# A change to a kernel

A Trainium2 kernel in raw Bass. Each change is traced through the code before it is run; then its result is given, and at the end why.

## The inputs

From the reference program:

~~~python
D_MODEL = 1024
BATCH = 1
SEQ = 512
DEPTH = 1
GMLP_WIDTH = 512
GMLP_GROUPS = 4
GMLP_GROUP_DIM = GMLP_WIDTH // GMLP_GROUPS
CHUNK = 128
ATTN_PATTERNS = ((128, 1), (512, 4), (2048, 16))
N_ATTN_GROUPS = len(ATTN_PATTERNS)
HEADS_PER_GROUP = 4
HEAD_DIM = 128
ATTN_GROUP_WIDTH = HEADS_PER_GROUP * HEAD_DIM
ATTN_WIDTH = N_ATTN_GROUPS * ATTN_GROUP_WIDTH
ROPE_DIM = HEAD_DIM // 4
ROPE_THETA = 500000.0
N_BRANCHES = 2
D_FF = 4 * D_MODEL
D_IN = 2 * GMLP_WIDTH + 3 * ATTN_WIDTH + N_BRANCHES * D_MODEL
NORM_EPS = 1e-6
MASK_VALUE = -1e30
DEPTH_2 = 2
CHUNK_2 = 64
N_MIXERS = 4
N_A = len(range(0, DEPTH_2, N_MIXERS))
N_B = len(range(1, DEPTH_2, N_MIXERS))
N_C = len(range(2, DEPTH_2, N_MIXERS))
N_D = len(range(3, DEPTH_2, N_MIXERS))
EPS = 1e-6
Q_BLOCK = 128
MLA_HEADS = 16
MLA_NOPE = 64
MLA_ROPE = 32
MLA_QK = MLA_NOPE + MLA_ROPE
MLA_V = 64
MLA_Q_RANK = 384
MLA_KV_RANK = 256
ROPE_BASE = 10000.0
ML_HEADS = 4
ML_QK = D_MODEL // 8
ML_V = D_MODEL // 4
def setup_inputs(seed=0):
    out = dict(first_inputs(seed))
    for name, value in second_inputs(seed + 1).items():
        if name != "x":
            out[name + "_2"] = value
    return out
def setup_inputs(seed=0):
    import zlib
    import numpy as np
    out = dict(_drawn_inputs(seed))
    spreads = {}
    factors = {'b_gate': 8.0,
     'ln_v_bias': 4.227,
     'norm_mix_2': 4.472,
     'norm_ffn_2': 3.105,
     'mla_q_norm_2': 8.0,
     'mla_kv_norm_2': 8.0,
     'mla_q_gain_2': 8.0,
     'mla_k_gain_2': 8.0,
     'mlstm_head_norm_2': 8.0}
    for name, (base, spread) in spreads.items():
        noise = np.random.default_rng([zlib.crc32(name.encode()), seed]).standard_normal(out[name].shape)
        drawn = base * np.exp(spread * noise) if base else spread * noise
        out[name] = __import__('jax').numpy.asarray(drawn.astype(out[name].dtype))
    for name, factor in factors.items():
        out[name] = (out[name] * factor).astype(out[name].dtype)
    return out
~~~

## The kernel

This version passes the check below. Parts that the changes do not touch are left out, as marked.

~~~python
from contextlib import ExitStack
import concourse.bass as bass
from concourse import mybir
P = 128
S = 512
D = 1024
NT = S // P
KD = D // P
UC = 2048
GW = 512
NG = 3
NH = 4
# ... lines 13 to 18 left out
LH, LQK, LV = 4, 128, 256
# ... lines 20 to 32 left out
class Count:
    def __init__(self, handle):
        self.sem, self.base = handle, 0
    def at(self, n):
        return self.base + n
    def passed(self, n):
        self.base += n
    def copy(self):
        c = Count(self.sem)
        c.base = self.base
        return c
# ... lines 44 to 64 left out
    at = {}
# ... lines 66 to 90 left out
        at[name] = len(units)
# ... lines 92 to 94 left out
        at[name] = len(units)
# ... lines 96 to 125 left out
    for _ in range(2):
        add(0, kpn(A["w_in"][0])[:, 0:1, 0:128])
    return units, at
def build(nc, A, out, stop_after=99):
    with ExitStack() as ctx:
# ... lines 131 to 134 left out
        units, at = plan_units(A)
# ... lines 136 to 146 left out
        NTH = sb("norm_T_hi", [P, KD, S], F32R)
        NTL = sb("norm_T_lo", [P, KD, S], F32R)
        AH = sb("act_T_hi", [P, 8, S], F32R)
        AL = sb("act_T_lo", [P, 8, S], F32R)
# ... lines 151 to 185 left out
        rs = count("rstd_ready")
        xn = count("normed_tiles")
        tp = count("transposed")
        th = count("T_hi_made")
        tl = count("T_lo_made")
        ev = count("psum_evacuated")
# ... lines 192 to 201 left out
        smk = count("scores_masked")
# ... lines 203 to 205 left out
        pte = count("probs_T_in_sbuf")
        pvd = count("values_done")
        ond = count("heads_normed")
# ... lines 209 to 233 left out
        drained = count("heads_gated")
# ... lines 235 to 245 left out
        def split_hi(act, u):
            act.wait_ge(w_ld[u % 2], ld_total[u])
            if u >= 2:
                act.wait_ge(gemm, release[u - 2])
            c = units[u].cols
            act.activation(WH[:, u % 2, 0:c], RAW[:, u % 2, 0:c], ACT.Copy).then_inc(w_hi, 1)
        def split_lo(dve, u):
            dve.wait_ge(w_hi, u + 1)
            c = units[u].cols
            dve.tensor_tensor(WL[:, u % 2, 0:c], RAW[:, u % 2, 0:c],
                              WH[:, u % 2, 0:c].bitcast(F32), SUB).then_inc(w_lo, 1)
        def loads(block, u0, u1):
            @block.sync
            def _(sp):
                for u in range(u0, u1):
                    load_unit(sp, u + 2)
# ... lines 262 to 286 left out
        def init_stage():
            rows = SCR[:, 4096:4096 + P]
            with nc.Block() as block:
                @block.sync
                def _(sp):
# ... lines 292 to 305 left out
                def _(act):
                    for row, v in ((8 * C_PRE, A["norm_mix_pre"][0]), (8 * C_MLP, A["norm_mlp_pre"][0]),
                                   (8 * C_N0, A["norm_mix_2"][0]), (8 * C_F0, A["norm_ffn_2"][0]),
                                   (8 * C_N1, A["norm_mix_2"][1]), (8 * C_F1, A["norm_ffn_2"][1]),
                                   (8 * C_HEAD, A["mlstm_head_norm_2"][0]), (8 * C_MISC, A["mla_q_norm_2"][0]),
                                   (8 * C_MISC + 3, A["mla_kv_norm_2"][0]), (8 * C_GATE, A["b_gate"][0])):
                        n = v.shape[0] // P
                        act.dma_start(rows[row:row + n, :], v.rearrange("(k p) -> k p", p=P)).then_inc(stage_ld.sem, 16)
                    split_hi(act, 0)
                @block.tensor
                def _(pe):
                    pe.wait_ge(stage_ld.sem, 10 * 16)
                    pe.wait_ge(param.sem, 2 * 16)
                    pe.transpose(PS[:, 0, 0:NCOL], rows[0:NCOL, :], IDENT[0:NCOL, 0:NCOL]).then_inc(tp.sem, 1)
                @block.vector
                def _(dve):
                    dve.memset(EPSC, EPS)
                    dve.memset(WFH[:, :, :].bitcast(F32), 0.0)
                    dve.memset(WFL[:, :, :].bitcast(F32), 0.0)
                    dve.memset(GC, 1.0).then_inc(cleared.sem, 1)
                    split_lo(dve, 0)
                    dve.wait_ge(tp.sem, 1)
                    dve.tensor_copy(COLS[:, :, :].rearrange("p a k -> p (a k)")[:, 0:NCOL], PS[:, 0, 0:NCOL]).then_inc(v1.sem, 1)
# ... lines 329 to 331 left out
        def norm_steps(which, bank0, natural=False):
            XN = SCR[:, 0:NT * D].rearrange("p (t d) -> p t d", t=NT)
            ssum, mean, root, rstd = (SM[:, i * NT:i * NT + NT] for i in range(4))
            sq, smk, xn, a1, ms, rt, rs, tp, th, tl = (c.copy() for c in norm_counts)
# ... lines 336 to 382 left out
            def ready(pe, k):
                pe.wait_ge(tl.sem, tl.at(k + 1))
            return norm_act, norm_dve, norm_pe, ready
        def gmlp():
# ... lines 387 to 399 left out
            norm_act, norm_dve, norm_pe, ready = norm_steps(C_PRE, 4)
            with nc.Block() as block:
                @block.sync
                def _(sp):
                    sp.dma_start(LG, A["ln_v_gain"][0:1, :].to_broadcast([P, GW])).then_inc(stage_ld.sem, 16)
                    sp.dma_start(LB, A["ln_v_bias"][0:1, :].to_broadcast([P, GW])).then_inc(stage_ld.sem, 16)
                    sp.dma_start(WS, A["w_spatial"][0].rearrange("g t s -> t g s")).then_inc(stage_ld.sem, 16)
                    sp.dma_start(BS, A["b_spatial"].to_broadcast([P, 4, P])).then_inc(stage_ld.sem, 16)
                    for u in range(u0, u0 + 4):
                        load_unit(sp, u + 2)
                @block.tensor
                def _(pe):
                    norm_pe(pe)
                    for j in range(2):
                        u = u0 + j
                        pe.wait_ge(w_lo, u + 1)
                        for t in range(NT):
                            group_N(pe, u, 0, 256, 256, KD, PS[:, 4 + t, 256 * j:256 * j + 256], t, NTH, NTL,
                                    ready=ready if j == t == 0 else None)
# ... lines 419 to 434 left out
                def _(act):
# ... lines 436 to 456 left out
                def _(dve):
# ... lines 458 to 496 left out
                    for g in range(4):
                        dve.wait_ge(th.sem, th.at(g + 1))
                        dve.tensor_tensor(AL[:, g, :], TMP[:, g, :], AH[:, g, :].bitcast(F32), SUB).then_inc(tl.sem, 1)
# ... lines 500 to 503 left out
        def dilated():
# ... lines 505 to 527 left out
            with nc.Block() as block:
                @block.sync
                def _(sp):
                    sp.dma_start(COS, A["c_cos1"]).then_inc(stage_ld.sem, 16)
                    sp.dma_start(SIN, A["c_sin1"]).then_inc(stage_ld.sem, 16)
                    for u in range(u0, u0 + 5 * NH + 2):
                        load_unit(sp, u + 2)
                @block.tensor
                def _(pe):
# ... lines 537 to 554 left out
                    def scores(h, t):
                        i = NT * h + t
                        if t == 0:
                            pe.wait_ge(ropes.sem, ropes.at(NG * (h + 1)))
                        if i:
                            pe.wait_ge(pte.sem, pte.at(i))
                            pe.wait_ge(bcd.sem, bcd.at(i))
                        for g, at_bank in enumerate((PS[:, 2, :], PS[:, 3, 0:P], PS[:, 3, P:2 * P])):
                            lo, hi = key_tiles(g, t)
                            mm = pe.matmul(at_bank, QK[:, h % 2, g, 0, t * P:t * P + P],
                                           QK[:, h % 2, g, 1, lo * P:hi * P], start=True, stop=True)
                        mm.then_inc(sc.sem, 1)
                    def turn(h, t):
                        i, js = NT * h + t, tiles(t)
                        pe.wait_ge(pex.sem, pex.at(i + 1))
                        for n2 in range(len(js)):
                            mm = pe.transpose(PS[:, 2 + n2 // 4, (n2 % 4) * P:(n2 % 4) * P + P],
                                              SB[:, n2 * P:n2 * P + P], IDENT[:, :])
                            if n2 % 4 == 3 or n2 == len(js) - 1:
                                mm.then_inc(ptr.sem, 1)
                    def values(h, t):
                        i, js = NT * h + t, tiles(t)
                        if t == 0:
                            pe.wait_ge(ev.sem, ev.at(NFILL * (h + 1)))
                        pe.wait_ge(pte.sem, pte.at(i + 1))
                        pe.wait_ge(bcd.sem, bcd.at(i + 1))
                        if i:
                            pe.wait_ge(ond.sem, ond.at(i))
                        for n2, (g, j) in enumerate(js):
                            mm = pe.matmul(PS[:, 5, 0:P], PT[:, n2 * P:n2 * P + P], VN[:, h % 2, j, g * P:g * P + P],
                                           start=n2 == 0, stop=n2 == len(js) - 1)
                        mm.then_inc(pvd.sem, 1)
                    def heads(h):
                        pe.wait_ge(ond.sem, ond.at(NT * (h + 1)))
                        if h:
                            pe.wait_ge(tl.sem, tl.at(h))
# ... lines 591 to 595 left out
                    for h in range(NH):
                        more = h + 1 < NH
# ... lines 598 to 615 left out
                def _(act):
# ... lines 617 to 630 left out
                    def store(h):
                        act.wait_ge(otd.sem, otd.at(h + 1))
                        act.activation(AH[:, 4 + h, :], PS[:, 6, :], ACT.Copy).then_inc(th.sem, 1)
                    for f in range(NFILL):
                        evac(0, f)
                    for h in range(NH):
                        more = h + 1 < NH
                        for t in range(NT):
# ... lines 639 to 647 left out
                            act.activation(PT[:, 0:512], PS[:, 2, :], ACT.Copy).then_inc(pte.sem, 1)
# ... lines 649 to 658 left out
                def _(dve):
# ... lines 660 to 675 left out
                    def store(h):
                        dve.wait_ge(th.sem, th.at(h + 1))
                        dve.tensor_tensor(AL[:, 4 + h, :], PS[:, 6, :], AH[:, 4 + h, :].bitcast(F32), SUB).then_inc(tl.sem, 1)
# ... lines 679 to 681 left out
                    for h in range(NH):
                        more = h + 1 < NH
                        for t in range(NT):
                            i, m = NT * h + t, len(tiles(t)) * P
                            dve.wait_ge(sc.sem, sc.at(i + 1))
                            for c, (b, o, w, m0) in enumerate(((2, 0, 512, (NT - 1 - t) * P), (3, 512, 2 * P, 7 * P))):
                                dve.tensor_tensor_reduce(SB[:, o:o + w], PS[:, b, 0:w], MASK[:, m0:m0 + w],
                                                         1.0, -3.0e38, ADD, MAXOP, mx[:, c:c + 1]).then_inc(smk.sem, 1)
                            dve.wait_ge(smk.sem, smk.at(2 * (i + 1)))
# ... lines 691 to 704 left out
                            dve.tensor_scalar(ON[:, t, :], PS[:, 5, 0:P], rden, None, MUL).then_inc(ond.sem, 1)
# ... lines 706 to 712 left out
        def gates(block):
# ... lines 714 to 717 left out
            def _(sp):
                for u in range(u0 + 2, u0 + 12):
                    load_unit(sp, u + 2)
            @block.tensor
            def _(pe):
# ... lines 723 to 742 left out
            def _(act):
                for j in range(2):
                    for q in range(4):
                        early = j == 0 and q < 2
# ... lines 747 to 763 left out
            def _(dve):
# ... lines 765 to 771 left out
                def lo(k):
                    dve.wait_ge(th.sem, th.at(k + 1))
                    dve.tensor_tensor(NTL[:, k, :], SG[:, k // 4, k % 4, :], NTH[:, k, :].bitcast(F32), SUB).then_inc(tl.sem, 1)
# ... lines 775 to 795 left out
            made, merged_in = tl.copy(), v1.copy()
            ev.passed(16); v1.passed(24); th.passed(KD); tl.passed(KD)
            def ready(pe, k):
                pe.wait_ge(made.sem, made.at(k + 1))
            def freed(pe, j, t):
                if j == 1:
                    pe.wait_ge(merged_in.sem, merged_in.at(16 + 2 * t + 1))
            return ready, freed
        def bank_sets(banks):
            up = (banks[0][0], banks[0][1], banks[1][0], banks[1][1])
            dn = (banks[0][2], banks[0][3], banks[1][2], banks[1][3])
            return up, dn, ((up, dn), (dn[0:2] + up[0:2], dn[2:4] + up[2:4]))
        def norm_halves(which, banks_a, banks_b, part, whole=False):
# ... lines 809 to 816 left out
            class Steps:
# ... lines 818 to 866 left out
                def lo(dve, h):
                    half = slice(2 * h * P, 2 * h * P + 2 * P)
                    for b, bank in enumerate((banks_a, banks_b)[h]):
                        dve.wait_ge(thc.sem, thc.at(KD * h + 2 * b + 2))
                        for q in range(2):
                            k = 2 * b + q
                            dve.scalar_tensor_tensor(NTL[:, k, half], PS[:, bank, 2 * q * P:2 * q * P + 2 * P], col(which, k),
                                                     NTH[:, k, half].bitcast(F32), MUL, SUB).then_inc(tlc.sem, 1)
                @staticmethod
                def ready(h):
                    def wait(pe, k):
                        if k % 2 == 0:
                            pe.wait_ge(tlc.sem, tlc.at(KD * h + k + 2))
                    return wait
# ... lines 881 to 885 left out
        def out_product(block, name, gain, banks, nxt, srch, srcl, ready, early, freed=None, ahead=0):
# ... lines 887 to 894 left out
            res, q0, q1, qm, qr, qs, qt = (c.copy() for c in (resid, p_s0, p_s1, p_m0, p_rt, p_rs, p_sc))
            def psum(b, t):
                return PS[:, banks[b][t], :].rearrange("p (a c) -> p a c", a=2)
            @block.sync
            def _(sp):
                if gain is not None:
                    sp.dma_start(G, gain.to_broadcast([P, D])).then_inc(stage_ld.sem, 16)
                for u in range(u0, u0 + 4):
# ... lines 903 to 914 stand in the diff
                    if k1 == KD:
                        mm.then_inc(gemm, 1)
                for step in early:
# ... lines 918 to 922 left out
                    for t in ts:
                        if k0 == 0 and freed:
                            freed(pe, j, t)
# ... lines 926 to 939 left out
            def _(act):
# ... lines 941 to 949 left out
                for j in range(ahead, 3):
                    split_hi(act, u0 + j + 1)
                if gain is not None:
# ... lines 953 to 961 left out
                    split_hi(act, u0 + 4)
# ... lines 963 to 968 left out
                    split_hi(act, u0 + 5)
                else:
# ... lines 971 to 978 left out
                    split_hi(act, u0 + 4)
# ... lines 980 to 983 left out
            def _(dve):
# ... lines 985 to 1042 left out
        def ffn(block, name, up, down, gain, up_banks, banks, norm, came, nxt, whole_in, last=False):
# ... lines 1044 to 1060 left out
            def _(sp):
# ... lines 1062 to 1090 left out
            def _(pe):
# ... lines 1092 to 1164 left out
            def _(act):
                def hidden(i, d):
                    for f in (2 * d, 2 * d + 1):
# ... lines 1168 to 1172 left out
                        act.activation(AH[:, f, :], HS[:, f, :], ACT.Copy).then_inc(fh.sem, 1)
# ... lines 1174 to 1248 left out
            def lo(dve, i, d):
                u = u0 + d + 1
                dve.wait_ge(w_hi, i * 4 + (u + 1))
                dve.tensor_tensor(WL[:, u % 2, :], RAW[:, u % 2, :], WH[:, u % 2, :].bitcast(F32),
                                  SUB).then_inc(w_lo, 1)
            @block.vector
            def _(dve):
                def hidden(i, d):
                    for f in (2 * d, 2 * d + 1):
                        dve.wait_ge(fh.sem, i * 4 + fh.at(f + 1))
                        dve.tensor_tensor(AL[:, f, :], HS[:, f, :], AH[:, f, :].bitcast(F32), SUB).then_inc(fl.sem, 1)
                def summed(i, d, first=False):
                    for t in range(NT):
                        dve.wait_ge(gemm, i * per_step + (gb + 4 + 4 * d + t + 1))
                        z = ACC[:, t, 512 * d:512 * d + 512]
                        if first:
                            dve.tensor_copy(z, PS[:, banks[t], :]).then_inc(acc.sem, 1)
                        else:
                            dve.tensor_tensor(z, PS[:, banks[t], :], z, ADD).then_inc(acc.sem, 1)
# ... lines 1268 to 1289 left out
                def add(b, t):
                    dve.wait_ge(gemm, done[b][t])
                    z = halves(ACC, b, t)
                    dve.tensor_tensor(z, PS[:, (banks, up_banks)[b][t], :], z, ADD).then_inc((res if gain is None else acc).sem, 1)
# ... lines 1294 to 1362 left out
        def mla_down(block, norm, came, banks, banks2):
# ... lines 1364 to 1374 left out
            def _(sp):
                for u in range(u0, u0 + 3):
                    load_unit(sp, u + 2)
            @block.gpsimd
            def _(pool):
                pool.wait_ge(kr_c.sem, kr_c.at(NT))
                pool.wait_ge(tp.sem, tp.at(3))
                for t in range(NT):
                    for c in range(NT):
                        pool.dma_start(KR[t::NT, c, :], KRR[32 * c:32 * c + 32, t, :]).then_inc(kr_ld.sem, 16)
            @block.tensor
            def _(pe):
                def first(t):
                    group_N(pe, u0, 0, 256, 256, KD, PS[:, banks[t], 0:256], t, NTH, NTL,
                            ready=None if t % 2 else norm.ready(t // 2))
# ... lines 1390 to 1413 left out
            def _(act):
# ... lines 1415 to 1441 left out
            def _(dve):
# ... lines 1443 to 1454 left out
                for k in range(3):
                    dve.wait_ge(th.sem, th.at(k + 1))
                    dve.scalar_tensor_tensor(in_place(AL[:, k, :]), by_tile(PS[:, banks[k], :]), col(C_MISC, k),
                                             in_place(AH[:, k, :].bitcast(F32)), MUL, SUB).then_inc(tl.sem, 1)
# ... lines 1459 to 1461 left out
                dve.reciprocal(rstd[:, 4:8], root[:, 4:8]).then_inc(rs.sem, 1)
                dve.wait_ge(rs.sem, rs.at(2))
                for t in range(NT):
                    dve.tensor_scalar(CKV[:, t, :], PS[:, banks2[t // 2], 256 * (t % 2):256 * (t % 2) + 256],
                                      rstd[:, 4 + t:5 + t], None, MUL).then_inc(xn.sem, 1)
# ... lines 1467 to 1469 left out
        def mla(block, CKV, banks):
# ... lines 1471 to 1517 left out
            order = fills[0] + fills[1] + heads01
# ... lines 1519 to 1532 left out
            tail = []
            SPLITS = {1: 4, 2: 5, 5: 6, 6: 7, 10: 8}
            @block.sync
            def _(sp):
                for u in range(u0, u0 + 8):
                    load_unit(sp, u + 2)
            @block.tensor
            def _(pe, ev=ev.copy(), tl=tl.copy(), pex=pex.copy(), a1=a1.copy(), pte=pte.copy(), ond=ond.copy()):
                def job(what):
                    m = idx[what]
                    if m >= 2:
                        pe.wait_ge(ev.sem, ev.at(emptied[m - 2]))
                        if order[m - 2][0] == "out":
                            pe.wait_ge(tl.sem, tl.at(order[m - 2][1] + 1))
                    kind = what[0]
                    if kind == "q":
                        ua = u0 + 2 * what[1]
                        if what == ("q", 0, 0):
                            pe.wait_ge(tl.sem, cq_made)
                        pe.wait_ge(w_lo, ua + 1)
                        group_N(pe, ua, 0, 384, 384, 3, PS[:, bank(m), 0:384], what[2], AH, AL)
                    elif kind == "kv":
                        ub = u0 + 2 * what[1] + 1
                        if what == ("kv", 0, 0):
                            pe.wait_ge(tl.sem, ckv_made)
# ... lines 1558 to 1565 left out
                    else:
                        pe.wait_ge(ond.sem, ond.at(2 * what[1] + 2))
# ... lines 1568 to 1570 left out
                def scores(n):
                    pe.wait_ge(ev.sem, ev.at(emptied[idx[("tr", 1, n)]]))
                    if n:
                        pe.wait_ge(smk.sem, smk.at(4 * n))
                    for t in S_AT:
                        b, c = S_AT[t]
                        w = (t + 1) * P
                        pe.matmul(PS[:, b, c:c + w], QT[:, n % 2, t * P:t * P + P], KT[:, n % 2, 0:w],
                                  start=True, stop=True).then_inc(sc.sem, 1)
                def turn(n):
                    pe.wait_ge(pex.sem, pex.at(4 * n + 4))
                    for c in range(3):
# ... lines 1583 to 1585 left out
                        elif c == 1 and n:
                            pe.wait_ge(pte.sem, pte.at(2 * n))
                        elif c == 2:
                            pe.wait_ge(pte.sem, pte.at(2 * n + 1))
# ... lines 1590 to 1592 left out
                def values(n):
                    pe.wait_ge(pte.sem, pte.at(2 * n + 2))
                    pe.wait_ge(a1.sem, a1.at(n + 1))
                    if n:
                        pe.wait_ge(ond.sem, ond.at(n))
                    for t in range(NT):
                        for j in range(t + 1):
                            mm = pe.matmul(PS[:, 6, t * MV:t * MV + MV], PT[:, off[t] + j * P:off[t] + j * P + P],
                                           VN[:, n // 4 % 2, j, n % 4, :], start=j == 0, stop=j == t)
                    mm.then_inc(pvd.sem, 1)
                def compressed():
                    pe.wait_ge(xn.sem, ckv_ready)
# ... lines 1605 to 1629 left out
            def _(act):
# ... lines 1631 to 1650 left out
                def squares(g, j):
                    if j:
                        act.wait_ge(xn.sem, xn.at(g + 1))
# ... lines 1654 to 1697 left out
                for n in range(MH):
# ... lines 1699 to 1702 left out
                    for k in (0, 2):
# ... lines 1704 to 1707 left out
                        act.activation(PT[:, 4 * k * P:w * P], PS[:, 3 + (3 * n + k) % 2, 0:(w - 4 * k) * P], ACT.Copy).then_inc(pte.sem, 1)
# ... lines 1709 to 1723 left out
            def _(dve):
                def shared_rope(g):
                    if g >= 2:
                        dve.wait_ge(tp.sem, tp.at(turned[idx[("tr", 1, 4 * g - 5)]]))
                    dve.tensor_copy(QK[:, g % 2, 1, :, :, MNOPE:MQK], KR.unsqueeze(2).to_broadcast([P, NT, 4, MROPE])).then_inc(xn.sem, 1)
# ... lines 1729 to 1734 left out
                def norm(g):
                    dve.wait_ge(rt.sem, rt.at(g + 1))
                    dve.reciprocal(rstd, root).then_inc(rs.sem, 1)
                    dve.wait_ge(rs.sem, rs.at(g + 1))
# ... lines 1739 to 1752 left out
                def mask(n):
                    if n:
                        dve.wait_ge(ptr.sem, ptr.at(3 * n))
                    for t in S_AT:
# ... lines 1757 to 1759 left out
                        dve.tensor_tensor_reduce(SB[:, off[t]:off[t] + w], PS[:, b, c:c + w], CM[:, 0, S - w:S], 1.0, -3.0e38,
                                                 ADD, MAXOP, mx[:, t:t + 1]).then_inc(smk.sem, 1)
                    dve.wait_ge(smk.sem, smk.at(4 * n + 4))
                    dve.tensor_scalar(nms[:, n % 2, :], mx, -scale, None, MUL).then_inc(smx.sem, 1)
                def normed(n):
# ... lines 1765 to 1768 left out
                    dve.tensor_tensor(ON[:, :, n % 2 * MV:n % 2 * MV + MV], PS[:, 6, 0:NT * MV].rearrange("p (t e) -> p t e", t=NT),
                                      rden[:, n % 2, :].unsqueeze(2).to_broadcast([P, NT, MV]), MUL).then_inc(ond.sem, 1)
                def out_lo(pair):
                    m = idx[("out", pair)]
                    dve.wait_ge(ev.sem, ev.at(emptied[m]))
                    dve.tensor_tensor(by_residue(NTL[:, pair, :]), in_order(PS[:, bank(m), :]),
                                      by_residue(NTH[:, pair, :].bitcast(F32)), SUB).then_inc(tl.sem, 1)
                split_lo(dve, u0 + 1)
                for k in range(2):
                    dve.wait_ge(th.sem, ckv_hi.at(k + 1))
                    dve.scalar_tensor_tensor(in_place(AL[:, 3 + k, :]), by_tile(PS[:, banks[k], :]), col(C_MISC, 3 + k),
                                             in_place(AH[:, 3 + k, :].bitcast(F32)), MUL, SUB).then_inc(tl.sem, 1)
# ... lines 1781 to 1792 left out
                split_lo(dve, u0 + 3)
                norm(0)
# ... lines 1795 to 1798 left out
                for n in range(MH):
# ... lines 1800 to 1806 left out
                    if n % 4 == 1 and g < 4:
                        norm(g)
# ... lines 1809 to 1819 left out
                    if n in SPLITS:
                        split_lo(dve, u0 + SPLITS[n])
                out_lo(MH // 2 - 1)
            made, masked = tl.copy(), smk.copy()
            tl.passed(8); ropes.passed(16); tp.passed(turned[-1]); ev.passed(emptied[-1])
            for s in (smk, sc, pex):
                s.passed(4 * MH)
            ptr.passed(3 * MH); pte.passed(2 * MH)
            for s in (a1, ond, pvd, smx, rcp):
                s.passed(MH)
            xn.passed(4); sq.passed(8); ms.passed(12); rt.passed(4); rs.passed(4); v1.passed(8); fs.passed(4); fr.passed(32)
            def freed(pe, j, t):
                if j == 0 and t < 3:
                    pe.wait_ge(masked.sem, masked.at(4 * MH))
                elif j == 0:
                    pe.wait_ge(made.sem, made.at(MH // 2 - 1))
            return tail, lambda pe, k: pe.wait_ge(made.sem, made.at(k + 1)), freed, (bank(len(order) - 2), bank(len(order) - 1))
        def mlstm(block, norm, came, banks):
            u0 = at["mlstm"]
# ... lines 1839 to 1850 left out
            BI = (SCR[0:LH, 4160:4161], SCR[32:32 + LH, 4160:4161])
            GI, LF, NB, RA, RNA, RNM, ONE = (SCR[0:LH, 11264 + 512 * i:11776 + 512 * i] for i in range(7))
# ... lines 1853 to 1855 left out
            res_in, added_in = came
            tail = []
            order = [("f", 0, f) for f in range(4)] + [("v", 0, 0), ("v", 0, 1)] + [("f", 0, f) for f in (4, 5)]
            for h in range(LH):
                more = h + 1 < LH
                order += [("f", h + 1, f) for f in range(2) if more]
                order += [("out", 2 * h - 2 + i) for i in range(2) if h]
                order += [("v", h + 1, i) for i in range(2) if more]
# ... lines 1864 to 1870 stand in the diff
                return gb + 6 * h + f + 1
            @block.sync
            def _(sp):
                sp.dma_start(WR, A["mlstm_w_if_2"][0].rearrange("(k p) n -> p k n", p=P)).then_inc(stage_ld.sem, 16)
                for c in range(2):
                    sp.dma_start(BI[c], A["mlstm_b_if_2"][0:1, LH * c:LH * c + LH].rearrange("o n -> n o")).then_inc(stage_ld.sem, 16)
                sp.dma_start(SEL[:, :, :], A["c_sel"]).then_inc(stage_ld.sem, 16)
                for u in range(u0, u0 + 12):
                    load_unit(sp, u + 2)
            @block.tensor
            def _(pe, ev=ev.copy(), drained=drained.copy(), xn=xn.copy()):
                def freed(m):
                    same = [n for n in range(m) if bank_of[n] == bank_of[m]]
                    if same:
                        n = same[-1]
                        if order[n][0] == "out":
                            pe.wait_ge(drained.sem, drained.at(order[n][1] + 1))
                        else:
                            pe.wait_ge(ev.sem, ev.at(emptied[n]))
                def first_half(f, h):
                    u, half, (off0, step) = u0 + f // 2, slice(2 * h * P, 2 * h * P + 2 * P), ((f % 2) * P, 256) if f < 2 else ((f % 2) * KD * P, P)
                    for k in range(KD):
                        if f == 0:
                            norm.ready(h)(pe, k)
                        w = slice(off0 + k * step, off0 + k * step + P)
                        mm = mm3(pe, PS[:, bank_of[f], half], WH[:, u % 2, w], WL[:, u % 2, w],
# ... lines 1897 to 1899 left out
                def job(what):
                    m = idx[what]
                    bank = bank_of[m]
                    freed(m)
# ... lines 1904 to 1919 left out
                    else:
                        k = what[1]
                        pe.wait_ge(xn.sem, xn.at(NT * (k // 2 + 1)))
# ... lines 1923 to 1925 left out
                def scores(h):
                    pe.wait_ge(ev.sem, ev.at(emptied[idx[("f", h, 3)]]))
                    if h:
                        pe.wait_ge(pte.sem, pte.at(2 * h))
                        pe.wait_ge(rs.sem, rs.at(h))
# ... lines 1931 to 1939 left out
                def turn(h):
                    pe.wait_ge(smk.sem, smk.at(4 * h + 4))
                    for i in range(NTRI):
                        mm = pe.transpose(PS[:, 2 + i // 4, (i % 4) * P:(i % 4) * P + P], ZB[:, i * P:i * P + P], IDENT[:, :])
                        if i % 4 == 3 or i == NTRI - 1:
                            mm.then_inc(ptr.sem, 1)
                def values(h):
                    pe.wait_ge(pte.sem, pte.at(2 * h + 2))
                    pe.wait_ge(rs.sem, rs.at(h + 1))
                    if h:
                        pe.wait_ge(ond.sem, ond.at(h))
                    for t in range(NT):
                        for j in range(t + 1):
                            mm = pe.matmul(PS[:, 6 + t // 2, (t % 2) * LV:(t % 2) * LV + LV],
                                           PT[:, off[t] + j * P:off[t] + j * P + P], VN[:, h % 2, j, :],
                                           start=j == 0, stop=j == t)
                    mm.then_inc(pvd.sem, 1)
# ... lines 1957 to 1959 left out
                norm.turned(pe, 1)
# ... lines 1961 to 1965 left out
                for k in range(KD):
                    mm = mm3(pe, PS[0:36, banks[4], :], WFH[:, k, :], WFL[:, k, :], NTH[:, k, :], NTL[:, k, :], k == 0, k == KD - 1)
# ... lines 1968 to 1970 left out
                job(("v", 0, 0))
                job(("v", 0, 1))
                job(("f", 0, 4))
                pe.wait_ge(v1.sem, v1.at(9))
                for t in range(NT):
                    for c, r in ((0, RNA), (4, RNM)):
                        mm = pe.transpose(PS[:, 6, 8 * t + c:8 * t + c + 4], r[:, t * P:t * P + P], IDENT[0:LH, 0:LH])
# ... lines 1978 to 2002 stand in the diff
            def _(act):
                def empty(what):
                    m = idx[what]
# ... lines 2006 to 2012 stand in the diff
                            act.activation(in_place(VT[:, f, :]), by_tile(bank), ACT.Copy).then_inc(ev.sem, 1)
                        elif f < 4:
                            act.activation(in_place(QK[:, h % 2, f - 2, :]), by_tile(bank), ACT.Copy,
# ... lines 2016 to 2022 left out
                def out_hi(k):
                    act.wait_ge(drained.sem, drained.at(k + 1))
                    act.activation(AH[:, k, :], OT[:, k % 2, :], ACT.Copy).then_inc(th.sem, 1)
                split_hi(act, u0 + 1)
                for t in (2, 3):
                    act.wait_ge(res_in.sem, res_in.at(added_in[1][t]))
                    norm.last_sum(act, t)
                norm.hi(act, 1)
                act.wait_ge(stage_ld.sem, stage_ld.at(64))
                for c in range(2):
                    mm = act.activation(WFH[:, :, 32 * c:32 * c + LH], WR[:, :, LH * c:LH * c + LH], ACT.Copy)
                mm.then_inc(a1.sem, 1)
                empty(("f", 0, 0))
                for c, row in enumerate((GI, LF)):
# ... lines 2037 to 2042 stand in the diff
                act.activation(LF, LF, ACT.Ln, bias=1.0).then_inc(a1.sem, 1)
                empty(("f", 0, 2))
# ... lines 2045 to 2051 left out
                for h in range(LH):
                    more = h + 1 < LH
                    for i, t in enumerate(S_AT):
                        w = (t + 1) * P
                        act.wait_ge(smx.sem, smx.at(4 * h + i + 1))
                        act.activation(ZB[:, off[t]:off[t] + w], ZB[:, off[t]:off[t] + w], ACT.Exp,
                                       bias=NACOL[:, t, h:h + 1]).then_inc(pex.sem, 1)
# ... lines 2059 to 2064 stand in the diff
                            act.wait_ge(pvd.sem, pvd.at(h))
# ... lines 2066 to 2072 stand in the diff
                        empty(("v", h + 1, 1))
                        for f in (2, 3, 4):
                            empty(("f", h + 1, f))
                    act.wait_ge(ond.sem, ond.at(h + 1))
                    for t in range(NT):
                        if h or t:
                            act.wait_ge(sq.sem, sq.at(4 * h + t))
                        act.activation(JUNK, HS[:, h % 2, t, :], ACT.Square,
                                       accum_out=ssum[:, t:t + 1]).then_inc(sq.sem, 1)
                    act.wait_ge(ms.sem, ms.at(h + 1))
                    act.activation(root, mean, ACT.Sqrt).then_inc(rt.sem, 1)
                    if more:
                        empty(("f", h + 1, 5))
                for i in range(2):
                    out_hi(2 * LH - 2 + i)
            @block.vector
            def _(dve):
                def lo(h, f):
                    split_lo(dve, u0 + 3 * h + f // 2 + 1)
                def drain(k):
                    dve.wait_ge(otd.sem, otd.at(k + 1))
                    dve.scalar_tensor_tensor(by_residue(OT[:, k % 2, :]), in_order(PS[:, bank_of[idx[("out", k)]], :]), col(C_HEAD, k),
                                             by_residue(OGT[:, k, :]), MUL, MUL).then_inc(drained.sem, 1)
                def out_lo(k):
                    dve.wait_ge(th.sem, th.at(k + 1))
                    dve.tensor_tensor(AL[:, k, :], OT[:, k % 2, :], AH[:, k, :].bitcast(F32), SUB).then_inc(tl.sem, 1)
                norm.normed(dve, 1)
                lo(0, 0)
                norm.lo(dve, 1)
                dve.wait_ge(a1.sem, a1.at(1))
                for c in range(2):
                    mm = dve.tensor_tensor(WFL[:, :, 32 * c:32 * c + LH], WR[:, :, LH * c:LH * c + LH],
                                           WFH[:, :, 32 * c:32 * c + LH].bitcast(F32), SUB)
                mm.then_inc(v1.sem, 1)
                dve.memset(ONE, 1.0).then_inc(c_cast.sem, 1)
                dve.wait_ge(gate.sem, gate.at(1))
                for c, row in enumerate((GI, LF)):
# ... lines 2110 to 2115 stand in the diff
                dve.wait_ge(v1.sem, v1.at(5))
                dve.tensor_tensor(RA, GI, NB, ADD).then_inc(v1.sem, 1)
                dve.wait_ge(v1.sem, v1.at(6))
                dve.tensor_tensor_scan(RNM, RA, RA, 0.0, MAXOP, MAXOP).then_inc(v1.sem, 1)
                dve.wait_ge(v1.sem, v1.at(7))
                dve.tensor_scalar(RNA, RNM, -1.0, None, MUL).then_inc(v1.sem, 1)
# ... lines 2122 to 2128 stand in the diff
                for h in range(LH):
                    more = h + 1 < LH
                    dve.wait_ge(bcd.sem, bcd.at(h + 1))
                    if h:
                        dve.wait_ge(ptr.sem, ptr.at(3 * h))
                    for t in S_AT:
                        w = (t + 1) * P
# ... lines 2136 to 2141 stand in the diff
                        dve.wait_ge(sc.sem, sc.at(4 * h + (1, 3, 4)[b - 2]))
                        dve.wait_ge(pex.sem, pex.at(4 * h + i + 1))
                        z = ZB[:, off[t]:off[t] + w]
                        dve.tensor_tensor_reduce(z, PS[:, b, c:c + w], z, 1.0, 0.0, MUL, ADD, den[:, t:t + 1]).then_inc(smk.sem, 1)
                    dve.wait_ge(smk.sem, smk.at(4 * h + 4))
# ... lines 2147 to 2150 left out
                    dve.reciprocal(rden, dmx).then_inc(rcp.sem, 1)
                    dve.wait_ge(ptr.sem, ptr.at(3 * h + 2))
                    if h:
# ... lines 2154 to 2160 stand in the diff
                    for i in range(2):
                        if h:
                            out_lo(2 * h - 2 + i)
                    dve.wait_ge(rcp.sem, rcp.at(h + 1))
                    dve.wait_ge(pvd.sem, pvd.at(h + 1))
                    dve.tensor_tensor(HS[:, h % 2, :, :], PS[:, 6:8, :].rearrange("p b (t e) -> p (b t) e", t=2),
                                      rden.unsqueeze(2).to_broadcast([P, NT, LV]), MUL).then_inc(ond.sem, 1)
                    if more:
                        lo(h + 1, 4)
# ... lines 2170 to 2174 left out
                    for t in range(NT):
                        dve.tensor_scalar(HS[:, h % 2, t, :], HS[:, h % 2, t, :], rstd[:, t:t + 1], None, MUL).then_inc(xn.sem, 1)
                for i in range(2):
# ... lines 2178 to 2184 stand in the diff
                s.passed(LH)
# ... lines 2186 to 2192 stand in the diff
        with nc.Block() as block:
            def all_ks(j):
                return (j, range(NT), 0, KD)
            made, freed = gates(block)
            banks = ((0, 1, 2, 3), (4, 5, 6, 7))
            up, dn, turn = bank_sets(banks)
            norm = norm_halves(C_MLP, *turn[0], quarters, whole=True)
            early = [(j, range(NT), k, k + 4) for k in (0, 4) for j in (0, 1)]
            came = out_product(block, "out1", A["norm_mix_post"][0:1, :], banks, norm, NTH, NTL, made, early, freed)
            after = norm_halves(C_N0, *turn[1], halves, whole=True)
            came = ffn(block, "ffn1", A["w_up"][0], A["w_down"][0], A["norm_mlp_post"][0:1, :], up, dn, norm, came, after, True)
            compressed = mla_down(block, after, came, dn, up)
            tail, made, freed, (spare, taken) = mla(block, compressed, dn)
            banks = ((0, 1, 2, spare), (3, 4, 6, taken))
            up, dn, turn = bank_sets(banks)
            norm = norm_halves(C_F0, *turn[0], quarters)
            early = [(0, range(2), 0, KD - 1), tail[0:1], (0, range(2, NT), 0, KD - 1), tail[1:2], tail[2:3],
                     (0, range(NT), KD - 1, KD), all_ks(1)]
# ... lines 2211 to 2222 stand in the diff
    c = {"c_ident": np.eye(P, dtype=np.float32)}
    i = np.arange(P)[:, None]
    j = np.arange(P)[None, :]
# ... lines 2226 to 2246 left out
    sel = np.zeros((LH, LH, P), np.float32)
    for h in range(LH):
# ... lines 2249 to 2279 left out
~~~

## The check

Each version is built for the chip and then run in the instruction-level simulator with its race detector on. The run must end, and the outputs must be finite and agree with the reference within bounds. A version can fail by a data race, a semaphore race, a deadlock, NaN or inf, wrong values, a read of memory that it has not written, or a refusal by the build. The simulator fills memory that was never written with NaN and refuses most reads of bytes that still belong to an earlier tile. The race detector takes semaphore waits and drains, with what follows from them, as order. Queue order serves between TensorE's matmuls and transposes, except in the row-tile case below; on another engine it does not order a compute instruction's write after an earlier compute instruction's read, whatever the distance. It also counts as data races, when nothing orders them, two engines on one PSUM bank and 32-partition quadrant, reads included; two matmuls from different row tiles of one tiling mode into one bank and quadrant; and two Pool instructions in which different Q7 cores both read or both write the same 16 partitions, the cores being counted from each operand's start partition. A wait on an engine's compute instruction covers its earlier compute instructions. Most reads of SBUF or PSUM bytes last written under another tensor's name are refused, padding included.

## Change 1, to the kernel above

~~~diff
--- before.py
+++ after.py
@@ -903,12 +903,13 @@
                     load_unit(sp, u + 2)
             @block.tensor
             def _(pe):
+                rows = list(range(KD + 1))
                 def part(j, t, k0, k1):
                     tt = slice(t * P, t * P + P)
                     o = PS[:, banks[j % 2][t], 256 * (j // 2):256 * (j // 2) + 256]
                     for k in range(k0, k1):
-                        if j == t == 0:
-                            ready(pe, k)
+                        if k == rows[0]:
+                            ready(pe, rows.pop(0))
                         w = slice(256 * k, 256 * k + 256)
                         mm = mm3(pe, o, srch[:, k, tt], srcl[:, k, tt], WH[:, (u0 + j) % 2, w], WL[:, (u0 + j) % 2, w],
                                  k == 0, k == KD - 1)
@@ -1864,7 +1865,7 @@
                 order += [("f", h + 1, f) for f in range(2, 6) if more]
             order += [("out", 2 * LH - 2 + i) for i in range(2)]
             idx = {job: m for m, job in enumerate(order)}
-            bank_of = [banks[m] if m < 4 else m % 2 for m in range(len(order))]
+            bank_of = [banks[m] if m < 4 else m % 2 for m in range(len(order) - 2)] + [6, 7]
             emptied = [sum(1 for job in order[:m + 1] if job[0] != "out") for m in range(len(order))]
             turned = [sum(1 for job in order[:m + 1] if job[0] == "v") for m in range(len(order))]
             def behind(h, f):
@@ -1978,25 +1979,25 @@
                 mm.then_inc(gate.sem, 1)
                 job(("f", 0, 5))
                 pe.wait_ge(v1.sem, v1.at(11))
-                for h in range(LH):
-                    more = h + 1 < LH
+                for h in range(LH - 1):
                     scores(h)
-                    if more:
-                        job(("f", h + 1, 0))
-                        job(("f", h + 1, 1))
+                    job(("f", h + 1, 0))
+                    job(("f", h + 1, 1))
                     turn(h)
                     for i in range(2):
                         if h:
                             job(("out", 2 * h - 2 + i))
-                    if more:
-                        job(("v", h + 1, 0))
-                        job(("v", h + 1, 1))
-                        job(("f", h + 1, 2))
-                        job(("f", h + 1, 3))
+                    job(("v", h + 1, 0))
+                    job(("v", h + 1, 1))
+                    job(("f", h + 1, 2))
+                    job(("f", h + 1, 3))
                     values(h)
-                    if more:
-                        job(("f", h + 1, 4))
-                        job(("f", h + 1, 5))
+                    job(("f", h + 1, 4))
+                    job(("f", h + 1, 5))
+                scores(LH - 1)
+                for i in range(2):
+                    job(("out", 2 * LH - 4 + i))
+                tail.extend((lambda: turn(LH - 1), lambda: values(LH - 1)))
                 for i in range(2):
                     tail.append(lambda i=i: job(("out", 2 * LH - 2 + i)))
             @block.scalar
@@ -2006,7 +2007,7 @@
                     bank = PS[:, bank_of[m], :]
                     if what[0] == "f":
                         h, f = what[1:]
-                        if f % 2 == 0 and (h or f):
+                        if f % 2 == 0 and (h or f == 4):
                             split_hi(act, u0 + 3 * h + f // 2 + 1)
                         act.wait_ge(gemm, behind(h, f))
                         if f < 2:
@@ -2037,6 +2038,7 @@
                     act.wait_ge(v1.sem, v1.at(2 + c))
                     act.activation(row, row, ACT.Tanh, scale=1.0 / CAP).then_inc(a1.sem, 1)
                 empty(("f", 0, 1))
+                split_hi(act, u0 + 2)
                 act.wait_ge(a1.sem, a1.at(3))
                 act.activation(LF, LF, ACT.Exp, scale=-CAP).then_inc(a1.sem, 1)
                 act.wait_ge(a1.sem, a1.at(4))
@@ -2059,6 +2061,9 @@
                     for f in (0, 1):
                         if more:
                             empty(("f", h + 1, f))
+                    if not more:
+                        for i in range(2):
+                            out_hi(2 * h - 2 + i)
                     for c in (0, 2):
                         act.wait_ge(ptr.sem, ptr.at(3 * h + c + 1))
                         if h and c == 0:
@@ -2066,7 +2071,7 @@
                         w = min(4 * c + 4, NTRI)
                         act.activation(PT[:, 4 * c * P:w * P], PS[:, 2 + c, 0:(w - 4 * c) * P], ACT.Copy).then_inc(pte.sem, 1)
                     for i in range(2):
-                        if h:
+                        if h and more:
                             out_hi(2 * h - 2 + i)
                     if more:
                         empty(("v", h + 1, 0))
@@ -2110,6 +2115,7 @@
                     dve.tensor_scalar(in_place(row), by_tile(PS[32 * c:32 * c + LH, banks[4], :]), BI[c], None, ADD).then_inc(v1.sem, 1)
                 dve.wait_ge(a1.sem, a1.at(2))
                 dve.tensor_scalar(GI, GI, CAP, None, MUL).then_inc(v1.sem, 1)
+                lo(0, 2)
                 dve.wait_ge(a1.sem, a1.at(5))
                 dve.wait_ge(c_cast.sem, c_cast.at(1))
                 dve.tensor_tensor_scan(NB, ONE, LF, 0.0, MUL, ADD).then_inc(v1.sem, 1)
@@ -2122,7 +2128,6 @@
                 dve.wait_ge(v1.sem, v1.at(8))
                 dve.tensor_tensor(RNM, NB, RNA, ADD).then_inc(v1.sem, 1)
                 dve.tensor_copy(AROW[:, :], RA).then_inc(v1.sem, 1)
-                lo(0, 2)
                 lo(0, 4)
                 dve.wait_ge(a1.sem, a1.at(6))
                 dve.tensor_copy(NACOL, PS[:, 6, 0:32].rearrange("p (t n) -> p t n", t=NT)[:, :, 0:4]).then_inc(v1.sem, 1)
@@ -2136,6 +2141,9 @@
                         dve.tensor_tensor(ZB[:, off[t]:off[t] + w], PS[:, 5, 0:w], CM[:, 1, S - w:S], ADD).then_inc(smx.sem, 1)
                     if more:
                         lo(h + 1, 0)
+                    else:
+                        for i in range(2):
+                            drain(2 * h - 2 + i)
                     for i, t in enumerate(S_AT):
                         b, c = S_AT[t]
                         w = (t + 1) * P
@@ -2154,7 +2162,7 @@
                         dve.wait_ge(pvd.sem, pvd.at(h))
                     dve.tensor_copy(PT[:, 4 * P:8 * P], PS[:, 3, :]).then_inc(rs.sem, 1)
                     for i in range(2):
-                        if h:
+                        if h and more:
                             drain(2 * h - 2 + i)
                     if more:
                         lo(h + 1, 2)
@@ -2178,7 +2186,7 @@
                     drain(2 * LH - 2 + i)
                 for i in range(2):
                     out_lo(2 * LH - 2 + i)
-            made = tl.copy()
+            made, drawn = tl.copy(), drained.copy()
             for s in (smk, sc, pex, smx, sq, xn):
                 s.passed(4 * LH)
             for s in (ond, pvd, rcp, bcd, ms, rt, rs, fr):
@@ -2186,7 +2194,10 @@
             stage_ld.passed(64); a1.passed(6); v1.passed(11); c_cast.passed(1); tp.passed(2 * LH); ev.passed(emptied[-1])
             gate.passed(2); drained.passed(2 * LH); th.passed(2 * LH)
             otd.passed(2 * LH); tl.passed(2 * LH); ptr.passed(3 * LH); pte.passed(2 * LH); fs.passed(2 * LH)
-            return tail, lambda pe, k: pe.wait_ge(made.sem, made.at(k + 1))
+            def freed(pe, j, t):
+                if j == 0:
+                    pe.wait_ge(drawn.sem, drawn.at(2 * LH + (-1, 0, -3, -2)[t]))
+            return tail, lambda pe, k: pe.wait_ge(made.sem, made.at(k + 1)), freed
         init_stage()
         gmlp()
         dilated()
@@ -2211,12 +2222,14 @@
             came = out_product(block, "out2", None, banks, norm, NTH, NTL, made, early, freed)
             after = norm_halves(C_N1, *turn[1], halves)
             came = ffn(block, "ffn2", A["ffn_w1_2"][0], A["ffn_w2_2"][0], None, up, dn, norm, came, after, False)
-            tail, made = mlstm(block, after, came, (dn[0], dn[1], up[0], up[1], 4))
-            banks = ((2, 3, 4, 5), (6, 7, 0, 1))
+            tail, made, freed = mlstm(block, after, came, (dn[0], dn[1], up[0], up[1], 4))
+            banks = ((6, 7, 0, 1), (2, 3, 4, 5))
             up, dn, turn = bank_sets(banks)
             norm = norm_halves(C_F1, *turn[0], quarters)
-            early = [(0, range(NT), 0, KD - 2), tail[0:1], tail[1:2], (0, range(NT), KD - 2, KD), all_ks(1)]
-            came = out_product(block, "out3", None, banks, norm, AH, AL, made, early)
+            old = KD - 2
+            early = [(0, (2, 3), 0, old - 2), tail[0:1], (0, (2, 3), old - 2, old), tail[1:2], (1, (2, 3), 0, old), (1, (0, 1), 0, old - 2),
+                     tail[2:3], tail[3:4], (1, (0, 1), old - 2, old), (0, (2, 3), old, KD), (0, (0, 1), 0, KD), (1, range(NT), old, KD)]
+            came = out_product(block, "out3", None, banks, norm, AH, AL, made, early, freed)
             ffn(block, "ffn3", A["ffn_w1_2"][1], A["ffn_w2_2"][1], None, up, dn, norm, came, None, False, last=True)
 def constants():
     import numpy as np
~~~

### Trace

1. The hunks in order:
   - `part`: `rows` replaces the `j == t == 0` test for calling `ready`.
   - `bank_of`: the last two "out" jobs move to PSUM banks 6 and 7.
   - PE of `mlstm`: head 3 is peeled. `scores(3)` and outs 4 and 5 stay; `turn(3)` and `values(3)` become `tail[0]` and `tail[1]`; outs 6 and 7 become `tail[2]` and `tail[3]`.
   - ACT: `split_hi(u0 + 2)` moves behind `empty(("f", 0, 1))`. In head 3 `out_hi(4)` and `out_hi(5)` move before the PT copies.
   - DVE: `lo(0, 2)` moves earlier. In head 3 `drain(4)` and `drain(5)` move ahead of the `smk` loop.
   - End of `mlstm`: `drawn` and a returned `freed` on `drained`.
   - `out3`: banks become ((6,7,0,1),(2,3,4,5)), with a new `early` of eight products and four tail calls.

2. `rows` holds 0 to 8. Out1's first step (j=0, k 0 to 3) pops 0 to 3; the j=1 step then sees `rows[0]` = 4, and k=4 pops later. After eight pops `rows[0]` = 8, which no k equals, so no index error occurs. In out3, k 0 to 3 pop at t=2, k=4 and 5 in the third step, and 6 and 7 in `(0, (2, 3), old, KD)`. Each k is awaited before its first use in issue order, and PE waits keep that order.

3. Does the job numbering still fit? Eight jobs come first, heads 0, 1 and 2 add 8, 10 and 10, and the last four outs are m = 36 to 39. Outs 4 and 5 take banks 0 and 1; outs 6 and 7 take 6 and 7. Banks 6 and 7 last held `values(3)`, read by the DVE product that increments `ond`. Job out 6 waits `xn.at(NT * (k // 2 + 1))` = `xn.at(16)`, issued later on DVE, so that read is covered.
   `freed` for out3 gives t=0 `drained` 7 (bank 6), t=1 8 (bank 7), t=2 5 (bank 0) and t=3 6 (bank 1). These match the drains of outs 6, 7, 4 and 5.

4. Early split: could `split_hi(u0 + 2)` overwrite weights in use? It waits `release[u - 2]`, the release of unit u0, and `empty(("f", 0, 1))` is already behind. `lo(0, 2)` waits on `w_hi`, and through it on that release. DVE reaches it after `a1.at(2)`, and ACT's Tanh, evacuation and split do not need it. This closes.

5. Moved drains: `drain(4)` rewrites OT slot 0, which `out_lo(2)` read on DVE. Queue order does not cover that write after read. However, `drain(4)` waits `otd.at(5)`, PE issued that transpose after `xn.at(12)`, and those `xn` instructions follow `out_lo(2)` on DVE. ACT's read in `out_hi(2)` is covered by the `th` wait inside `out_lo(2)`. PE issues outs 4 and 5 right behind `scores(3)`, so DVE is not stuck there. ACT has done its exponentials before `out_hi(4)`, so `pex` arrives for the `smk` loop.

6. When do the tail calls evaluate their waits? `tail.extend((lambda: turn(LH - 1), lambda: values(LH - 1)))` only stores them. `out_product` calls them from `for step in early:`, after `mlstm` returned.
   Before returning, `mlstm` runs `for s in (smk, sc, pex, smx, sq, xn): s.passed(4 * LH)`. `passed` does `self.base += n` in place, and `at` computes `self.base + n` at call time.
   The PE function takes `ev=ev.copy(), drained=drained.copy(), xn=xn.copy()`, which are the counts `job` uses. `mla`, whose "out" tail is deferred the same way, copies its own counts as defaults too.

7. Is `smk` protected likewise? `turn` reads `pe.wait_ge(smk.sem, smk.at(4 * h + 4))`, and `smk` is not among the three defaults. Let B be `smk`'s base on entry. The emission inside `mlstm` would have given B + 16 for h=3. Emitted from the tail, the base is B + 16, so the wait asks for B + 32.
   DVE's increments in `mlstm` are four per head over four heads, reaching B + 16. No printed line after `mlstm` increments `smk`; only out3 and ffn3 follow, which are product and feed-forward stages. Their own counters would in any case lie behind PE.

8. What stands behind that PE wait? PE stops at `tail[0]`, after `(0, (2, 3), 0, 4)`. Without `turn(3)` there are no new `ptr` increments, so ACT stops at `ptr.at(3 * h + c + 1)` with h=3, c=0, and DVE at `ptr.at(3 * h + 2)`. Neither gets to later code that could raise `smk`. The cycle closes on every schedule.
   `values` has the same defect: `pte.at(2 * n + 2)`-style values use `pte.at(2 * h + 2)` = base + 8 on top of the advanced `pte` (`pte.passed(2 * LH)`), and also `rs` and `ond`.

9. A second place: `(1, (2, 3), 0, old)` precedes `tail[2]`. Product j=1 uses unit u0+1 of out3. The `mlstm` splits end with `split_hi(act, u0 + 3 * h + f // 2 + 1)` at h=3, f=4, which is mlstm unit 12, out3's first. Out3's next unit is split by `for j in range(ahead, 3): split_hi(act, u0 + j + 1)`, with `ahead` left at 0.
   That ACT code is queued behind `out_hi(6)`, which waits for `drain(6)`. That drain waits for `otd` from job out 6, which is `tail[2]`, issued after the j=1 products. The line where PE waits on `w_lo` lies in the omitted 918 to 922. With such a wait this is a second cycle; without it the weights would be read unready.

10. Remaining places: banks 2 to 5 for j=1 have no `freed` wait, but `values(3)` was meant to cover their reads through `pte` and `rs`. Operand kinds and engines are unchanged, and nothing new is allocated.

11. Weighing: the moved drains, banks and splits close. The stale-base wait in step 7 is met first, is certain on every schedule, and stops PE, ACT and DVE together; step 9 would stop the run independently. The forecast is that the kernel hangs in `tail[0]`.

Verdict before the run: it deadlocks (chance of passing: 3 in 100).

### Result

The version deadlocked.

~~~text
DeadlockException: Deadlock detected!
simulate(): machine quiescent with 25 timeline(s) still parked — deadlock:
  core 0 I-11116: parked on SemWait { wait: SyncWait { sync_type: semaphore, id: 132, ant_name: Some("probs_transposed"), wait_mode: sem_ge_imm, wait_value: Some(90), wait_reg: None }, receive_overhead_ns: 4 }
  core 0 I-11361: parked on SemWait { wait: SyncWait { sync_type: semaphore, id: 132, ant_name: Some("probs_transposed"), wait_mode: sem_ge_imm, wait_value: Some(91), wait_reg: None }, receive_overhead_ns: 11 }
  core 0 I-11392: parked on SemWait { wait: SyncWait { sync_type: semaphore, id: 103, ant_name: Some("weights_lo_made"), wait_mode: sem_ge_imm, wait_value: Some(133), wait_reg: None }, receive_overhead_ns: 0 }
  core 0 I-11431: parked on SemWait { wait: SyncWait { sync_type: semaphore, id: 129, ant_name: Some("scores_masked"), wait_mode: sem_ge_imm, wait_value: Some(131), wait_reg: None }, receive_overhead_ns: 29 }
[cut]
~~~

## Trying a fix

Steps 7 and 8: PE asks `scores_masked` for 131, 16 too many, so `probs_transposed` 90 and 91 stay unmet; `smk`, `pte`, `rs` and `ond` need entry copies. Step 9: `weights_lo_made` 133 is likely SP's load wait; unit u0 + 1 is split only after outs 6 and 7.

~~~diff
--- before.py
+++ after.py
@@ -1880,5 +1880,5 @@
                     load_unit(sp, u + 2)
             @block.tensor
-            def _(pe, ev=ev.copy(), drained=drained.copy(), xn=xn.copy()):
+            def _(pe, ev=ev.copy(), drained=drained.copy(), xn=xn.copy(), smk=smk.copy(), pte=pte.copy(), rs=rs.copy(), ond=ond.copy()):
                 def freed(m):
                     same = [n for n in range(m) if bank_of[n] == bank_of[m]]
@@ -2228,6 +2228,6 @@
             norm = norm_halves(C_F1, *turn[0], quarters)
             old = KD - 2
-            early = [(0, (2, 3), 0, old - 2), tail[0:1], (0, (2, 3), old - 2, old), tail[1:2], (1, (2, 3), 0, old), (1, (0, 1), 0, old - 2),
-                     tail[2:3], tail[3:4], (1, (0, 1), old - 2, old), (0, (2, 3), old, KD), (0, (0, 1), 0, KD), (1, range(NT), old, KD)]
+            early = [(0, (2, 3), 0, old - 2), tail[0:1], (0, (2, 3), old - 2, old), tail[1:2], tail[2:3], tail[3:4],
+                     (1, (2, 3), 0, old), (1, (0, 1), 0, old), (0, (2, 3), old, KD), (0, (0, 1), 0, KD), (1, range(NT), old, KD)]
             came = out_product(block, "out3", None, banks, norm, AH, AL, made, early, freed)
             ffn(block, "ffn3", A["ffn_w1_2"][1], A["ffn_w2_2"][1], None, up, dn, norm, came, None, False, last=True)
~~~

The copies freeze the entry bases, so both deferred calls ask for counts that head 3 delivers. With outs 6 and 7 issued before any j=1 product, ACT and DVE can reach the split of unit u0 + 1. The unit 0 products around `turn` and `values` remain. The risks are the unseen `gemm` waits, which must tolerate t = 2, 3 finishing before 0, 1, and a memory overlap that the deadlock hid. Passing is likelier than not. Chance of passing: 80 in 100.

The patched version passed the check.

The run confirms that the patched version ends with values within bounds; it was not run on a chip. It cures the fault, but neither hunk ran alone, so the need for the reorder rests on the code. That hunk gives up part of the change: no j=1 product now stands between `values(3)` and outs 6 and 7. Splitting out3's second unit ahead of `out_hi(6)` would be another place. The reading of 133 as SP's wait guesses at left-out `load_unit`.

## Why change 1 failed

A wait emitted by a deferred call takes its counter's base at call time, and `passed` moves that base in place. This rule comes from the code of `Count`. Before the change `turn` and `values` were called inside `mlstm`, ahead of `passed`.

The second rule is that a product may not precede, on PE, a tail job on whose result the split of its weights is queued. The earlier `early` placed both tail calls before `all_ks(1)`.

A chip would hang too: no instruction supplies the missing increments, and the Trainium skill's page "Debugging Trainium Hangs" names unsatisfiable semaphore waits as a cause.

The trace in hindsight. Steps 6 to 8 decided it, and they hold. Step 9's second cycle rests partly on a PE `w_lo` wait in left-out lines; the patched version takes that order away and passes, which agrees with the step, but no run shows the cycle alone. Step 10 left the cover of banks 2 to 5 loose; the patched version keeps those banks and ran clean, though with its j=1 products after outs 6 and 7.

To carry over. When instruction emission is deferred past the function that owns its counters, check every counter read at call time against later in-place advances, and check that any weight split needed before the deferred step is not queued behind that step's result.
